# A change to a kernel

A Trainium2 kernel in raw Bass. Each change is traced through the code before it is run; then its result is given, and at the end why.

## The inputs

From the reference program:

~~~python
D_MODEL = 1024
BATCH = 1
SEQ = 512
DEPTH = 1
CHUNK = 64
BAND_CHUNKS = 9
ATTN_HEADS = 8
HEAD_DIM = 64
ATTN_WIDTH = ATTN_HEADS * HEAD_DIM
POOL_WINDOWS = (2, 4, 8, 16)
POOL_GROUPS = len(POOL_WINDOWS)
POOL_WIDTH = D_MODEL // 2
POOL_GROUP_DIM = POOL_WIDTH // POOL_GROUPS
MAX_REL_DIST = 256
N_REL = 2 * MAX_REL_DIST + 1
D_FF = 2816
CONV_WIDTH = 3
N_BRANCH = 2
IN_WIDTH = 3 * ATTN_WIDTH + POOL_WIDTH + N_BRANCH * D_MODEL
EPS = 1e-6
D_MIX = D_MODEL
D_PLE = 256
DA = D_MIX // 2
HA = 4
DA_V = DA // HA
DA_QK = DA_V // 2
DB = D_MIX - DA
HB = 16
DB_H = DB // HB
D_IN = 3 * DA + 3 * DB
GRID_W = 64
WIN_R = 8
WIN_C = 16
Q_COLS = 16
K_COLS = 32
ROPE_THETA = 10000.0
Q_BLOCK = 128
NEG = -1e30
N_GROUPS = 4
EXPERTS_PER_GROUP = 8
N_EXPERTS = N_GROUPS * EXPERTS_PER_GROUP
TOP_K = 2
D_EXPERT = 512
MOE_BLOCK = 128
_drawn_inputs = setup_inputs
def setup_inputs(seed=0):
    out = dict(first_inputs(seed))
    for name, value in second_inputs(seed + 1).items():
        if name != "x":
            out[name + "_2"] = value
    return out
def setup_inputs(seed=0):
    import zlib
    import numpy as np
    out = dict(_drawn_inputs(seed))
    spreads = {}
    factors = {'b_gate': 7.363,
     'rel_bias': 3.162,
     'conv_b': 3.314,
     'g_mix_2': 3.873,
     'g_qa_2': 4.955,
     'g_ka_2': 4.646,
     'lam_q1_2': 3.019,
     'g_sub_2': 5.012,
     'g_qb_2': 8.0,
     'g_kb_2': 8.0,
     'rpb_2': 5.716,
     'g_ffn_2': 3.219,
     'g_plg_2': 32.985,
     'g_ple_2': 35.725}
    for name, (base, spread) in spreads.items():
        noise = np.random.default_rng([zlib.crc32(name.encode()), seed]).standard_normal(out[name].shape)
        drawn = base * np.exp(spread * noise) if base else spread * noise
        out[name] = __import__('jax').numpy.asarray(drawn.astype(out[name].dtype))
    for name, factor in factors.items():
        out[name] = (out[name] * factor).astype(out[name].dtype)
    return out
~~~

## The kernel

This version passes the check below. Parts that the changes do not touch are left out, as marked.

~~~python
from collections import deque
from contextlib import ExitStack
import numpy as np
import concourse.bass as bass
from concourse import mybir
F32 = mybir.dt.float32
F32R = mybir.dt.float32r
I32 = mybir.dt.int32
ACT = mybir.ActivationFunctionType
ALU = mybir.AluOpType
AX = mybir.AxisListType.X
NTOK, D = 512, 1024
TT, KD = 4, 8
UNIT = 2048
NS = 4
NSPLIT = 3
# ... lines 17 to 19 left out
R0 = HT0 + 8192
# ... lines 21 to 29 left out
LAM0 = 0.8 - 0.6 * float(np.exp(0.0))
KB = [0, 8, 24, 32]
# ... lines 32 to 54 left out
def ffn_order():
    steps = [([0, 1, 2], [0, 1])]
    for n in range(1, 5):
# ... lines 58 to 64 stand in the diff
        keys += [("ap", i), ("ga", i), ("gb", i)]
    keys += [("wo", i) for i in range(4)]
# ... lines 67 to 82 left out
def stagger(count, steps, gap=3):
    for n in range(gap * (count - 1) + steps):
        for t in range(count):
            if 0 <= n - gap * t < steps:
                yield t, n - gap * t
class Psum:
    def __init__(self):
        self.filled, self.emptied, self.at, self.turn = [0] * 8, [0] * 8, {}, 0
    def put(self, key, banks=range(8), counted=True):
        b = banks[self.turn % len(banks)]
        self.turn += 1
        self.at[key] = (b, self.filled[b], self.emptied[b])
        self.filled[b] += counted
        self.emptied[b] += 1
class Steps:
    def __init__(self, sem):
        self.sem, self.n = sem, 0
    def mark(self, ins):
        ins.then_inc(self.sem, 1)
        self.n += 1
def build(nc, x_d, wd, w1_d, w3_d, w2_d, cols_d, rows_d, cst_d, wr_d, wpg_d, pT_d, tb_d, nb_d, out_d):
    with ExitStack() as ctx:
        def sb(name, shape, dt=F32):
            return ctx.enter_context(nc.sbuf_tensor(name, shape, dt))
        def sem(name):
            return ctx.enter_context(nc.semaphore(name))
        X = sb("X", [128, TT, D])
        cols = sb("cols", [128, NCOLS])
        rows = sb("rows", [128, NROWS])
        rowb = sb("rowb", [128, D])
# ... lines 113 to 120 left out
        def overlay(name, o, *shape, dt=F32R):
            with ExitStack() as s:
                if o:
                    s.enter_context(nc.sbuf_tensor(name + "_before", [128, o], F32))
                return s.enter_context(nc.sbuf_tensor(name, [128, *shape], dt))
# ... lines 126 to 131 stand in the diff
        ST = [overlay(f"ST{i}", A0 + 10240 + 512 * i, NTOK) for i in range(6)]
        YH, YL = ([overlay(f"{n}{i}", A0 + 13312 + o + 2048 * i, D) for i in range(3)] for n, o in (("YH", 0), ("YL", 1024)))
        PH, PL = ([overlay(f"{n}{i}", A0 + 14336 + o + 4096 * i, UNIT) for i in range(2)]
# ... lines 135 to 140 left out
        def col(name, i=0, n=1):
            o = COLS[name][0]
            return cols[:, o + i:o + i + n]
# ... lines 144 to 149 left out
        ident = con("ident")
        iota = con("iota")
        def mem(o, *shape):
            n = int(np.prod(shape))
            assert o + n <= M_SZ, (o, shape)
            v = M[:, o:o + n]
            if len(shape) == 2:
                v = v.rearrange("p (a b) -> p a b", a=shape[0])
            if len(shape) == 3:
                v = v.rearrange("p (a b c) -> p a b c", a=shape[0], b=shape[1])
            return v
        def region(o, *shape):
            return mem(R0 + o, *shape)
# ... lines 163 to 165 left out
        def stat(n=1):
            a = st[:, o_st[0]:o_st[0] + n]
            o_st[0] += n
            assert o_st[0] <= 1760
            return a
# ... lines 171 to 179 left out
        act_own, dve_own, pool_own = (Steps(sem(n)) for n in ("act_own", "dve_own", "pool_own"))
        n_sqrt, n_scaled, n_hi, n_keep_hi, n_keep_lo = (
            sem(n) for n in ("n_sqrt", "n_scaled", "n_hi", "n_keep_hi", "n_keep_lo"))
# ... lines 183 to 185 left out
        a_neg, a_exp, a_norm, a_pv, ya_hi = (sem(n) for n in ("a_neg", "a_exp", "a_norm", "a_pv", "ya_hi"))
# ... lines 187 to 193 stand in the diff
        o_sq, o_ms, o_sqrt, o_norm, o_hi = (sem(n) for n in ("o_sq", "o_ms", "o_sqrt", "o_norm", "o_hi"))
# ... lines 195 to 199 left out
        ps = Psum()
        six = range(6)
# ... lines 202 to 257 left out
        WOVEN = [(("h", 2 + n // 4, n % 4), j) for n in range(8) for j in range(2)] + [(("vb", f), j) for f in range(4) for j in range(2)]
        woven_by = [min(len(WOVEN), (3 * i + 4) // 2) for i in range(len(DIF) + 3)]
# ... lines 260 to 267 stand in the diff
                ps.put(("ds", i, 1), range(4))
# ... lines 269 to 273 left out
            if i in TURN_AT:
                for t in range(TT):
# ... lines 276 to 292 stand in the diff
                ps.put(("no", (i - 3) // 4), [6 + (i - 3) // 4 % 2], counted=False)
            if 2 <= i <= len(NBR) + 1:
# ... lines 295 to 304 left out
        for key in ("rlt", "rk"):
# ... lines 306 to 360 left out
        def claim(e, key):
            b, _, emptied = ps.at[key]
            if emptied:
                e.wait_ge(out_of[b], emptied)
            return bank[b], full[b]
        def filled(e, key):
            b, n, _ = ps.at[key]
            e.wait_ge(full[b], n + 1)
            return bank[b], out_of[b]
        def held(key):
            b = ps.at[key][0]
            return bank[b], out_of[b]
        def fills_of(key):
            return full[ps.at[key][0]]
        def taken(e, key):
            b, _, n = ps.at[key]
            e.wait_ge(out_of[b], n + 1)
        keys, NDENSE = unit_order()
        unit = {key: n for n, key in enumerate(keys)}
# ... lines 380 to 389 left out
        slot_of, slot_round, slot_after, last_in = {}, {}, {}, {}
        for n in range(NDENSE):
            b = n % NS if n < TWO else (n - TWO) % 2
# ... lines 393 to 400 stand in the diff
                n = to_place.popleft()
                slot_of[n], slot_after[n] = open_slots.popleft()
                slot_round[n] = rounds[slot_of[n]]
# ... lines 404 to 435 left out
        for g, (_, u) in enumerate(QK):
# ... lines 437 to 441 left out
        for key in [("in", 4), ("wo", 0), ("in2", 0), ("in2", 2), ("in2", 4)]:
# ... lines 443 to 459 left out
        def unit_read(e, key):
            by = read_by[key]
            if isinstance(by, int):
                e.wait_ge(w_used, by)
            else:
                b, n, _ = ps.at[by]
# ... lines 466 to 472 stand in the diff
        def split_bufs(n):
            if n < NDENSE:
                return w_hi[SPLIT_BUF[n]], w_lo[SPLIT_BUF[n]]
            return PH[plg_split[n] % 2], PL[plg_split[n] % 2]
        def split_act(e, n):
            hi, _ = split_bufs(n)
            unit_ready(e, n)
            e.activation(hi[:, :], slots[slot_of[n]], ACT.Copy).then_inc(split_hi_done, 1)
        def split_dve(e, n):
            hi, lo = split_bufs(n)
            e.wait_ge(split_hi_done, split_index(n) + 1)
            e.tensor_tensor(lo[:, :], slots[slot_of[n]], hi[:, :], ALU.subtract).then_inc(split_lo_done, 1)
        def next_split_act(e, key):
            unit_read(e, key)
            split_act(e, unit[key] + NSPLIT)
        def next_split_dve(e, key):
            split_dve(e, unit[key] + NSPLIT)
        def split_ready(e, key):
            e.wait_ge(split_lo_done, split_index(unit[key]) + 1)
        def parts(key, k):
            hi, lo = split_bufs(unit[key])
            return (v[:, :].rearrange("p (k n) -> p k n", k=k) for v in (hi, lo))
# ... lines 495 to 501 stand in the diff
        NORM_N = (0, 4, 8, None, 12)
        NORM_ST = [[[stat(), stat(), stat()] for _ in range(TT)] for _ in range(5)]
        eps = con("eps")
        def norm_xs(R, t):
            return NORM_XS[R][t % len(NORM_XS[R])]
        def ht_place(t, h):
            return slice(None), slice(4 * h, 4 * h + 4), slice(t * 128, (t + 1) * 128)
        def load_gain(e, R):
            o = BIG[GAIN_OF[R]]
            e.dma_start(GAIN[R][:, :], rows_d[:, o:o + D].to_broadcast([128, D])).then_inc(d_gain, 16)
        def norm_act(e, R, t, s):
            ss, sq, r = NORM_ST[R][t]
            if s == 0:
# ... lines 515 to 517 left out
                if R in (1, 2):
                    e.wait_ge(xadd, 4 * (R - 1) + t + 1)
# ... lines 520 to 524 left out
                e.activation(sq, ss, ACT.Sqrt, scale=1.0 / D, bias=eps).then_inc(n_sqrt, 1)
            if s == 3 and R != 3:
                for h in range(2):
                    b, _ = filled(e, ("n", R, t, h))
                    e.activation(HTH[ht_place(t, h)], b[:, :].rearrange("p (k n) -> p k n", k=4), ACT.Copy).then_inc(n_hi, 1)
# ... lines 530 to 546 stand in the diff
                                       op1=ALU.mult).then_inc(n_scaled, 1)
            if s == 4 and R != 3:
                for h in range(2):
                    b, empties = held(("n", R, t, h))
                    e.wait_ge(n_hi, 2 * (NORM_N[R] + t) + h + 1)
                    e.tensor_tensor(HTL[ht_place(t, h)], b[:, :].rearrange("p (k n) -> p k n", k=4), HTH[ht_place(t, h)],
                                    ALU.subtract).then_inc(empties, 1)
# ... lines 554 to 563 stand in the diff
                b, fills = claim(e, ("n", R, t, h))
                for k in range(4):
                    at = (4 * h + k) * 128
                    m = e.transpose(b[:, k * 128:(k + 1) * 128], norm_xs(R, t)[:, at:at + 128], ident)
                m.then_inc(fills, 1)
# ... lines 569 to 591 left out
        def res_dve(e, Q, t, s):
# ... lines 593 to 601 left out
            if s == 0 and Q == 1:
                for h in range(2):
                    at = slice(h * 512, (h + 1) * 512)
# ... lines 605 to 624 left out
        def gemm3_T(e, key, n0, out, fills, hi, lo, k0=0):
# ... lines 626 to 631 left out
        ht = [[v[:, k, :] for k in range(KD)] for v in (HTH, HTL)]
# ... lines 633 to 661 left out
        def evac_act(e, dst, key, scale=None):
            b, empties = filled(e, key)
            e.activation(dst, b[:, :], ACT.Copy, **({} if scale is None else {"scale": scale})).then_inc(empties, 1)
        def evac_dve(e, dst, key, scale=None):
            b, empties = filled(e, key)
            if scale is None:
                e.tensor_copy(dst, b[:, :]).then_inc(empties, 1)
            else:
                e.tensor_scalar(dst, b[:, :], scale, None, ALU.mult).then_inc(empties, 1)
        def load_dense(e, n):
            if slot_after[n] is not None:
                e.wait_ge(split_lo_done, slot_after[n] + 1)
            e.dma_start(slots[slot_of[n]], source(keys[n])).then_inc(w_ready[slot_of[n]], 16)
# ... lines 675 to 681 left out
        def load_row(e, name):
            o = BIG[name]
            e.dma_start(rowb[:, :], rows_d[:, o:o + D].to_broadcast([128, D])).then_inc(d_rowb, 16)
# ... lines 685 to 1137 left out
        QN = [region(10240 + 512 * i, 512) for i in range(5)]
        QB = [region(12288 + 512 * i, 512) for i in range(3)] + [rowb[:, 512 * i:512 * i + 512] for i in range(2)]
        T1 = [region(6144 + 512 * i, 512) for i in range(2)]
        T2 = [region(7168 + 512 * i, 512) for i in range(2)]
        QK_ST = [[stat(8) for _ in range(3)] for x in range(8)]
        QB_ST = [[stat(64) for _ in range(3)] for G in (2, 3)]
        ROPE = [rowb[:, 512 * i:512 * i + 512].rearrange("p (i t d) -> p i t d", i=2, t=TT) for i in range(2)]
        SPL = [SPLIT0 + 2 * UNIT * i for i in range(3)]
        vbJ, Vj = mem(SPL[0], 4, 4, 256), mem(SPL[1], 8, 512)
# ... lines 1147 to 1248 left out
        def qk_scale_dve(e, x):
            G, t = x // 4, x % 4
            ss, sq, r = QK_ST[x]
# ... lines 1252 to 1291 left out
        def qb_place(G, t):
# ... lines 1293 to 1307 stand in the diff
                e.wait_ge(h_rope, 8)
                for x in range(8):
                    filled(e, ("ht", x // 4, x % 4))
            if n >= 5:
                filled(e, ("ht", 2 + (n - 5) // 4, (n - 5) % 4))
# ... lines 1313 to 1318 stand in the diff
            e.wait_ge(h_sq, 9 + n)
            ss = QB_ST[G - 2][0]
            e.tensor_reduce(ss[:, 16 * t:16 * t + 16], SQ[0].rearrange("p (h d) -> p h d", h=16), AX, ALU.add).then_inc(h_ms, 1)
        def qb_root_act(e, G):
            ss, sq, r = QB_ST[G - 2]
            e.wait_ge(h_ms, 4 * G + 4)
            e.activation(sq, ss, ACT.Sqrt, scale=1.0 / 32, bias=eps).then_inc(h_sqrt, 1)
        def qb_scale_dve(e, G):
            ss, sq, r = QB_ST[G - 2]
            e.wait_ge(h_sqrt, 8 + G - 1)
            dve_own.mark(e.reciprocal(r, sq))
            e.wait_ge(dve_own.sem, dve_own.n)
            for t in range(TT):
                taken(e, ("h", G, t))
                q3 = qb_place(G, t).rearrange("p (h d) -> p h d", h=16)
                e.tensor_tensor(q3, q3, r[:, 16 * t:16 * t + 16].unsqueeze(2).to_broadcast([128, 16, 32]), ALU.mult).then_inc(h_qn, 1)
        OR = region(10240, 4, 512)
# ... lines 1336 to 1338 left out
        QM = [region(2048 * i, 4, 512) for i in range(2)]
        NB = [mem(SPL[2], 4, 3, 256), mem(2 * UNIT, 4, 3, 256)]
        lam = stat(6)
# ... lines 1342 to 1347 stand in the diff
            unit_read(e, ("in2", 11))
            load_nb(e, 0)
        def spread(e, hg):
            for hh in range(4):
                src = qbT[32 * hh:32 * hh + 32, hg, :].rearrange("p (r j c) -> p j r c", j=4, c=16)
                dst = QM[hg % 2][32 * hh:32 * hh + 32, hh, :].rearrange("p (j r c) -> p j r c", j=4, c=16)
                e.tensor_copy(dst, src).then_inc(q_spread, 1)
            e.wait_ge(q_spread, 4 * hg + 4)
# ... lines 1356 to 1364 left out
        def dif_pe(e):
            for i in range(len(DIF) + 3):
# ... lines 1367 to 1388 left out
                if i >= 3:
# ... lines 1390 to 1393 left out
                    if qt == 0:
                        claim(e, ("do", h))
                    taken(e, ("dt", i - 3))
                    for k in range(4):
# ... lines 1398 to 1416 stand in the diff
                        e.wait_ge(d_mx, 2 * i + s + 1)
# ... lines 1418 to 1421 left out
                        b, empties = held(("ds", i, s))
                        e.activation(E[i % 3], b[:, :], ACT.Exp, bias=nm[:, s:s + 1], accum_out=rs[:, s:s + 1]).then_inc(empties, 1)
                if 2 <= i <= len(DIF) + 1:
# ... lines 1425 to 1437 stand in the diff
                if i >= 3 and DIF[i - 3][1] == 3:
                    h = DIF[i - 3][0]
# ... lines 1440 to 1450 stand in the diff
                                       lam[:, i:i + 1]).then_inc(lam_dot, 1)
            e.wait_ge(lam_exp, 1)
# ... lines 1453 to 1458 stand in the diff
                    for s in range(2):
                        b, _ = filled(e, ("ds", i, s))
                        e.tensor_reduce(nm[:, s:s + 1], b[:, :], AX, ALU.max, negate=True).then_inc(d_mx, 1)
                if 1 <= i <= len(DIF):
# ... lines 1463 to 1470 left out
                    dve_own.mark(e.tensor_scalar(E2[j % 3], E2[j % 3], rr[:, 2:3], None, ALU.mult))
# ... lines 1472 to 1485 stand in the diff
                    b, empties = held(("do", h))
                    e.tensor_copy(OR[:, :, h * 128:(h + 1) * 128],
# ... lines 1488 to 1500 stand in the diff
        catR = [v[:, :, :].rearrange("p f (r c) -> p f r c", c=64) for v in (HTH, HTL)]
        def nbr_sp(e):
            taken(e, ("do", 3))
            load_nb(e, 1)
            for hg in (2, 3):
                load_dense(e, NDENSE - 4 + hg)
                for hp in range(2):
                    taken(e, ("ns", 4 * hg - 5, hp))
                load_nb(e, hg)
        def nbr_pool(e):
            for hg in (2, 3):
# ... lines 1512 to 1537 stand in the diff
                        for f in range(4):
                            taken(e, ("oa", f))
                    b, fills = claim(e, ("o2a", t, h))
                    split_ready(e, ("out2", 2 * h))
                    gemm3_rows(e, ("out2", 2 * h), 0, t, b).then_inc(fills, 1)
                if i >= 3:
                    hg, j = NBR[i - 3]
# ... lines 1545 to 1558 left out
                if 2 <= i <= len(NBR) + 1:
                    e.wait_ge(n_norm, i - 1)
                    for half in range(2):
                        b, fills = claim(e, ("nt", i - 2, half))
                        for g in range(4):
# ... lines 1564 to 1569 stand in the diff
            if i >= 3:
# ... lines 1571 to 1574 left out
        def nbr_act(e):
            taken(e, ("do", 3))
# ... lines 1577 to 1599 stand in the diff
                    for jj in range(4):
                        b, _ = held(("no", hg))
                        e.activation(catR[0][:, 4 + hg, :, 16 * jj:16 * jj + 16],
                                     b[:, jj * 128:(jj + 1) * 128].rearrange("p (r c) -> p r c", c=16),
                                     ACT.Copy).then_inc(no_hi, 1)
# ... lines 1605 to 1612 left out
        def nbr_score_dve(e, i):
            hg, j = NBR[i]
            mx, nm, rs, rr = NBR_ST[i]
            jt = (0, 1, 1, 2)[j]
            e.wait_ge(d_nb[hg % 2], 16 * (hg // 2 + 1))
# ... lines 1618 to 1625 left out
            for hp in range(2):
# ... lines 1627 to 1648 stand in the diff
                    e.wait_ge(n_exp, 4 * i)
# ... lines 1650 to 1666 stand in the diff
                    hg = NBR[i - 3][0]
                    e.wait_ge(no_hi, 4 * hg + 4)
# ... lines 1669 to 1674 left out
        def out2_pe(e):
            for hg in range(4):
                taken(e, ("no", hg))
            for t in range(TT):
                for h in range(2):
                    split_ready(e, ("out2", 2 * h + 1))
                    b, fills = claim(e, ("o2", t, h))
# ... lines 1682 to 1694 stand in the diff
            e.tensor_tensor(dst, b[:, :], dst, ALU.add).then_inc(empties, 1)
        def out2_dve(e):
# ... lines 1697 to 1703 stand in the diff
                norm_dve(e, 3, t, s)
        def out2_pool(e):
# ... lines 1706 to 1713 stand in the diff
                if before == "nbr":
                    taken(e, ("ns", len(NBR) - 1, 1))
                    e.wait_ge(n_exp, 4 * len(NBR))
                    e.wait_ge(n_pv, len(NBR))
# ... lines 1718 to 1749 left out
        def route_logits_pe(e, t):
            if t == 0:
                e.wait_ge(d_wr, 16)
            b, fills = claim(e, ("rl", t))
            for h in range(2):
                taken(e, ("n", 3, t, h))
            for k in range(KD):
                m = e.matmul(b[0:36, 0:128], wr[:, k, :], XNT[:, k, t * 128:(t + 1) * 128], start=(k == 0), stop=(k == KD - 1))
            m.then_inc(fills, 1)
# ... lines 1759 to 1868 left out
        PL_ST = [[stat(2), stat(), stat(), stat(), stat()] for _ in range(TT)]
# ... lines 1870 to 1998 left out
        def moe_dve(e):
            for what, i, *half in MOE:
# ... lines 2001 to 2030 left out
                if what == "second":
                    for h in range(2):
                        b, empties = held(("y2", i, h))
                        at = slice(None), slice(h * 512, (h + 1) * 512)
# ... lines 2035 to 2037 left out
                if what == "scatter":
                    for t in (2 * half[0], 2 * half[0] + 1):
                        for h in range(2):
                            dst = X[:, t, h * 512:(h + 1) * 512]
# ... lines 2042 to 2049 left out
        def ple_dve(e, t):
            ss2, ss, ms, sq, r = PL_ST[t]
# ... lines 2052 to 2054 left out
            e.tensor_scalar(ms, ss, 1.0 / D, EPS, ALU.mult, ALU.add).then_inc(pl_ms, 1)
# ... lines 2056 to 2058 left out
            for h in range(2):
                b, empties = held(("pl", t, h))
# ... lines 2061 to 2068 stand in the diff
                    if i == 0:
                        e.wait_ge(rt_w32, 1)
# ... lines 2071 to 2224 left out
        sem(n) for n in ("o_init", "o_load", "o_own", "o_sel", "o_gath", "o_xe", "o_hid", "o_silu", "o_hd", "o_turn", "o_hT",
                         "o_second", "o_y", "o_scat", "o_add"))
# ... lines 2227 to 2234 left out
        for w, src in zip((wA, wB, wC), w_d):
# ... lines 2236 to 2242 left out
        for src, dst in ((RK, rc), (W32, wc)):
# ... lines 2244 to 2410 left out
def kernel(**inputs):
# ... lines 2412 to 2415 left out
    for name, a in _layout({k: np.asarray(v) for k, v in inputs.items()}).items():
        a = np.ascontiguousarray(a)
        arrays[f"in_{name}"] = a
        args.append(nc.dram_tensor(f"in_{name}", a.shape, mybir.dt.from_np(a.dtype), kind="ExternalInput").ap())
# ... lines 2420 to 2423 left out
~~~

## The check

Each version is built for the chip and then run in the instruction-level simulator with its race detector on. The run must end, and the outputs must be finite and agree with the reference within bounds. A version can fail by a data race, a semaphore race, a deadlock, NaN or inf, wrong values, a read of memory that it has not written, or a refusal by the build. The simulator fills memory that was never written with NaN and refuses most reads of bytes that still belong to an earlier tile. The race detector takes semaphore waits and drains, with what follows from them, as order. Queue order serves between TensorE's matmuls and transposes, except in the row-tile case below; on another engine it does not order a compute instruction's write after an earlier compute instruction's read, whatever the distance. It also counts as data races, when nothing orders them, two engines on one PSUM bank and 32-partition quadrant, reads included; two matmuls from different row tiles of one tiling mode into one bank and quadrant; and two Pool instructions in which different Q7 cores both read or both write the same 16 partitions, the cores being counted from each operand's start partition. A wait on an engine's compute instruction covers its earlier compute instructions. Most reads of SBUF or PSUM bytes last written under another tensor's name are refused, padding included.

## Change 1, to the kernel above

~~~diff
--- before.py
+++ after.py
@@ -58,7 +58,7 @@
         steps.append(([2 * n + 1, 2 * n + 2], [2 * n, 2 * n + 1] if n < 4 else [8]))
     steps.append(([], [9, 10]))
     return steps
-OUT2 = (0, 2, 3, 1)
+OUT2 = (0, 2, 1, 3)
 def unit_order():
     keys = [("in", i) for i in range(8)]
     for i in range(4):
@@ -126,6 +126,8 @@
         HTH, HTL = overlay("HTH", HT0, KD, NTOK), overlay("HTL", HT0 + 4096, KD, NTOK)
         w_hi = [overlay(f"w_hi{i}", SPLIT0 + 2 * UNIT * i, UNIT) for i in range(NSPLIT)]
         w_lo = [overlay(f"w_lo{i}", SPLIT0 + 2 * UNIT * i + UNIT, UNIT) for i in range(NSPLIT)]
+        w_hi.append(overlay("w_hi3", R0, UNIT))
+        w_lo.append(overlay("w_lo3", R0 + 6144, UNIT))
         AH, AL = overlay("AH", R0, NATILE, NTOK), overlay("AL", R0 + NATILE * NTOK, NATILE, NTOK)
         XSH, XSL = overlay("XSH", A0, TT, D), overlay("XSL", A0 + 4096, TT, D)
         S = overlay("S", A0 + 8192, TT, 4 * C)
@@ -187,7 +189,7 @@
         mixed, mt_hi, mt_lo = sem("mixed"), sem("mt_hi"), sem("mt_lo")
         f_c1, f_gelu, f_prod, f_hi, f_lo = (sem(n) for n in ("f_c1", "f_gelu", "f_prod", "f_hi", "f_lo"))
         h_sq, h_ms, h_sqrt, h_rope, h_qn = (sem(n) for n in ("h_sq", "h_ms", "h_sqrt", "h_rope", "h_qn"))
-        gq_done, lam_dot, lam_exp = sem("gq_done"), sem("lam_dot"), sem("lam_exp")
+        gq_done, gs_done, lam_dot, lam_exp = sem("gq_done"), sem("gs_done"), sem("lam_dot"), sem("lam_exp")
         d_mx, d_w, d_pv = sem("d_mx"), sem("d_w"), sem("d_pv")
         q_spread, n_neg, n_exp, n_norm, n_pv, no_hi = (
             sem(n) for n in ("q_spread", "n_neg", "n_exp", "n_norm", "n_pv", "no_hi"))
@@ -260,8 +262,9 @@
         WOVEN_AT = [WOVEN[woven_by[i - 1] if i else 0:woven_by[i]] for i in range(len(DIF) + 3)]
         DONE_AT = [[key for key, j in at if j] for at in WOVEN_AT]
         done_in = {key: i for i, at in enumerate(DONE_AT) for key in at}
-        TURN_AT = {done_in["h", G, 3] + 2: G for G in (2, 3)}
-        VJ_AT = {16: range(0, 3), 17: range(3, 6), 18: range(6, 8)}
+        ROOT_AT, TURN_AT = {5: 2, 13: 3}, {6: 2, 16: 3}
+        SPLIT_AT = {5: 6, 8: 7, 11: 8}
+        OA_EARLY, NBR_FROM = {17: 0, 18: 1}, 17
         for i in range(len(DIF) + 3):
             if i < len(DIF):
                 ps.put(("ds", i, 0), range(4))
@@ -276,17 +279,23 @@
                     ps.put(("ht", TURN_AT[i], t), range(4))
             if i >= 3 and (i - 3) % 4 == 0:
                 ps.put(("do", (i - 3) // 4), [6 + (i - 3) // 4 % 2], counted=False)
-            for v in VJ_AT.get(i, ()):
-                ps.put(("vj", v), (4, 5))
+            if i in OA_EARLY:
+                ps.put(("oa", OA_EARLY[i]), (4, 5))
+            if i == NBR_FROM:
+                for hp in range(2):
+                    ps.put(("ns", 0, hp), range(4))
         NBR = [(hg, j) for hg in range(4) for j in range(4)]
-        OA_AT = {1: (0, 1), 2: (2, 3)}
-        O2A_AT = {i: (n % 4, n // 4) for n, i in enumerate((3, 5, 6, 8, 10, 12, 13, 15))}
+        OA_AT = {0: 2, 2: 3}
+        VJ_AT = {0: range(0, 4), 1: range(4, 8)}
+        O2A_AT = {i: (n % 4, n // 4) for n, i in enumerate((4, 6, 8, 10, 14, 16, 17, 18))}
         for i in range(len(NBR) + 3):
-            if i < len(NBR):
+            if 0 < i < len(NBR):
                 for hp in range(2):
                     ps.put(("ns", i, hp), six)
-            for h in OA_AT.get(i, ()):
-                ps.put(("oa", h), six)
+            for v in VJ_AT.get(i, ()):
+                ps.put(("vj", v), six)
+            if i in OA_AT:
+                ps.put(("oa", OA_AT[i]), six)
             if i in O2A_AT:
                 ps.put(("o2a", *O2A_AT[i]), six)
             if i >= 3 and (i - 3) % 4 == 0:
@@ -393,8 +402,8 @@
             slot_of[n], slot_round[n], slot_after[n] = b, rounds[b], last_in.get(b)
             rounds[b] += 1
             last_in[b] = n
-        open_slots = deque([(slot_of[n], n) for n in (NDENSE - 2, NDENSE - 1)] + [(i, "nbr") for i in (2, 3, 7, 9, 10, 11, 6)]
-                           + [(i, "out2") for i in (8, 4, 5)])
+        open_slots = deque([(slot_of[n], n) for n in (NDENSE - 2, NDENSE - 1)] + [(i, "nbr") for i in (2, 3, 9, 11, 6)]
+                           + [(i, "out2") for i in (7, 10, 8, 4, 5)])
         to_place = deque(range(NDENSE, len(keys)))
         def place():
             while open_slots and to_place:
@@ -466,7 +475,7 @@
                 e.wait_ge(full[b], n + 1)
         def unit_ready(e, n):
             e.wait_ge(w_ready[slot_of[n]], 16 * (slot_round[n] + 1))
-        SPLIT_BUF = [n % NSPLIT for n in range(69)] + [0, 0, 2, 0]
+        SPLIT_BUF = [n % NSPLIT for n in range(69)] + [0, 2, 0, 3]
         plg_split = {unit["plg", i]: i for i in range(4)}
         def split_index(n):
             return n if n < NDENSE else NDENSE + plg_split[n]
@@ -495,7 +504,7 @@
         FACC = region(6144, 4, 1024)
         XNT = area(8192, 8, 512)
         NORM_XS = ([region(8256 + 1024 * i, 1024) for i in range(4)], [region(1024 * i, 1024) for i in range(4)],
-                   [FACC[:, t, :] for t in range(TT)], [region(o, 1024) for o in (5120, 8192, 9216)],
+                   [FACC[:, t, :] for t in range(TT)], [*(region(o, 1024) for o in (5120, 8192, 9216)), rowb[:, :]],
                    [area(1024 * i, 1024) for i in range(3)])
         GAIN = (region(4096, 1024), region(4096, 1024), region(12288, 1024), region(12288, 1024), rowb)
         GAIN_OF = ("mix_pre", "ffn_pre", "mix2", "ffn2", "plg")
@@ -530,17 +539,13 @@
             if s == 3 and R == 3:
                 b, empties = filled(e, ("n", 3, t, 0))
                 e.activation(XNT[ht_place(t, 0)], b[:, :].rearrange("p (k n) -> p k n", k=4), ACT.Copy).then_inc(empties, 1)
-                filled(e, ("o2", 3, 1))
-                e.activation(XSH[:, t, :], norm_xs(R, t), ACT.Copy).then_inc(n_keep_hi, 1)
         def norm_dve(e, R, t, s):
             ss, sq, r = NORM_ST[R][t]
             if s == 1:
                 e.wait_ge(n_sqrt, 4 * R + t + 1)
                 dve_own.mark(e.reciprocal(r, sq))
                 e.wait_ge(d_gain, 16 * (R + 1))
-                if t == 3 and R == 3:
-                    e.wait_ge(n_keep_lo, 1)
-                if t == 3 and R in (3, 4):
+                if t == 3 and R == 4:
                     filled(e, ("n", R, 0, 1))
                 e.wait_ge(dve_own.sem, dve_own.n)
                 e.scalar_tensor_tensor(out=norm_xs(R, t), in0=X[:, t, :], scalar=r, in1=GAIN[R][:, :], op0=ALU.mult,
@@ -554,10 +559,13 @@
             if s == 3 and R == 3:
                 b, empties = filled(e, ("n", 3, t, 1))
                 e.tensor_copy(XNT[ht_place(t, 1)], b[:, :].rearrange("p (k n) -> p k n", k=4)).then_inc(empties, 1)
-        def keep_pool(e, t, s):
-            if s == 4:
-                e.wait_ge(n_keep_hi, t + 1)
-                e.tensor_tensor(XSL[:, t, :], norm_xs(3, t), XSH[:, t, :], ALU.subtract).then_inc(n_keep_lo, 1)
+        def keep_act(e, t):
+            e.wait_ge(n_scaled, 4 * 3 + t + 1)
+            filled(e, ("o2", 3, 1))
+            e.activation(XSH[:, t, :], norm_xs(3, t), ACT.Copy).then_inc(n_keep_hi, 1)
+        def keep_pool(e, t):
+            e.wait_ge(n_keep_hi, t + 1)
+            e.tensor_tensor(XSL[:, t, :], norm_xs(3, t), XSH[:, t, :], ALU.subtract).then_inc(n_keep_lo, 1)
         def norm_pe(e, R, t):
             e.wait_ge(n_scaled, 4 * R + t + 1)
             for h in range(2):
@@ -1293,15 +1301,6 @@
             return QB[(4 * (G - 2) + t) % 5]
         def woven_act(e, key):
             b, empties = filled(e, key)
-            if key[0] == "vb":
-                f = key[1]
-                if f == 0:
-                    unit_read(e, ("in2", 9))
-                b4 = b[:, :].rearrange("p (r c) -> p r c", c=64)
-                for j in range(4):
-                    a = e.activation(vbJ[:, f, j, :].rearrange("p (r c) -> p r c", c=32), b4[:, :, KB[j]:KB[j] + 32], ACT.Copy)
-                a.then_inc(empties, 1)
-                return
             _, G, t = key
             n = 4 * (G - 2) + t
             if n == 0:
@@ -1313,6 +1312,22 @@
             e.wait_ge(h_ms, 8 + n)
             e.activation(SQ[0], b[:, :], ACT.Square).then_inc(h_sq, 1)
             e.activation(qb_place(G, t), b[:, :], ACT.Copy).then_inc(empties, 1)
+        def vb_parts(e, key):
+            b, empties = filled(e, key)
+            unit_read(e, ("in2", 9))
+            b4 = b[:, :].rearrange("p (r c) -> p r c", c=64)
+            for j in range(4):
+                yield vbJ[:, key[1], j, :].rearrange("p (r c) -> p r c", c=32), b4[:, :, KB[j]:KB[j] + 32], j == 3, empties
+        def vb_act(e, key):
+            for dst, src, last, empties in vb_parts(e, key):
+                a = e.activation(dst, src, ACT.Copy)
+                if last:
+                    a.then_inc(empties, 1)
+        def vb_dve(e, key):
+            for dst, src, last, empties in vb_parts(e, key):
+                a = e.tensor_copy(dst, src)
+                if last:
+                    a.then_inc(empties, 1)
         def woven_dve(e, key):
             _, G, t = key
             n = 4 * (G - 2) + t
@@ -1342,6 +1357,7 @@
         lam_t = [stat(64), stat(64)]
         DIF_ST = [[stat(2), stat(2), stat(3)] for _ in DIF]
         OA_ST = [stat(16) for _ in range(3)]
+        gs_ = stat()
         def load_nb(e, hg):
             e.dma_start(NB[hg % 2], nb_d[hg, :, :].rearrange("p (h j k) -> p h j k", h=4, j=3)).then_inc(d_nb[hg % 2], 16)
         def dif_sp(e):
@@ -1398,19 +1414,50 @@
                         m = e.matmul(held(("do", h))[0][:, qt * 128:(qt + 1) * 128], WT[(i - 3) % 3][:, k * 128:(k + 1) * 128],
                                      Va[:, k, h * 128:(h + 1) * 128], start=(k == 0), stop=(k == 3))
                     m.then_inc(d_pv, 1)
-                for v in VJ_AT.get(i, ()):
-                    b, fills = claim(e, ("vj", v))
-                    if v == 0:
-                        for f in range(4):
-                            taken(e, ("vb", f))
-                    for f in range(4):
-                        m = e.transpose(b[:, f * 128:(f + 1) * 128], vbJ[:, f, v // 2, v % 2 * 128:(v % 2 + 1) * 128], ident)
-                    m.then_inc(fills, 1)
+                if i in OA_EARLY:
+                    oa_pe(e, OA_EARLY[i])
+                if i == NBR_FROM:
+                    nbr_scores_pe(e, 0)
+        def oa_pe(e, h):
+            b, fills = claim(e, ("oa", h))
+            e.wait_ge(o_norm, h + 1)
+            for t in range(TT):
+                m = e.transpose(b[:, t * 128:(t + 1) * 128], OR[:, t, h * 128:(h + 1) * 128], ident)
+            m.then_inc(fills, 1)
+        def oa_root_act(e, hs):
+            ss, sd, r = OA_ST
+            at = slice(4 * hs[0], 4 * hs[-1] + 4)
+            e.wait_ge(o_ms, hs[-1] + 1)
+            e.activation(sd[:, at], ss[:, at], ACT.Sqrt, scale=1.0 / 128, bias=eps).then_inc(o_sqrt, 1)
+        def oa_scale_dve(e, n, hs):
+            ss, sd, r = OA_ST
+            at = slice(4 * hs[0], 4 * hs[-1] + 4)
+            e.wait_ge(o_sqrt, n + 1)
+            dve_own.mark(e.reciprocal(r[:, at], sd[:, at]))
+            for h in hs:
+                taken(e, ("do", h))
+            e.wait_ge(dve_own.sem, dve_own.n)
+            for h in hs:
+                o3 = OR[:, :, h * 128:(h + 1) * 128]
+                e.tensor_tensor(o3, o3, r[:, 4 * h:4 * h + 4].unsqueeze(2).to_broadcast([128, 4, 128]), ALU.mult).then_inc(o_norm, 1)
+        def oa_hi_act(e, h):
+            b, _ = filled(e, ("oa", h))
+            if h == 0:
+                filled(e, ("vb", 3))
+                e.wait_ge(gs_done, 1)
+            e.activation(HTH[:, h, :], b[:, :], ACT.Copy, scale=gs_).then_inc(o_hi, 1)
+        def oa_lo_dve(e, h):
+            b, empties = held(("oa", h))
+            e.wait_ge(o_hi, h + 1)
+            e.scalar_tensor_tensor(out=HTL[:, h, :], in0=b[:, :], scalar=gs_, in1=HTH[:, h, :], op0=ALU.mult,
+                                   op1=ALU.subtract).then_inc(empties, 1)
         def dif_act(e):
             e.wait_ge(lam_dot, 2)
             e.activation(lam[:, 2:4], lam[:, 0:2], ACT.Exp).then_inc(lam_exp, 1)
             e.wait_ge(split_lo_done, TWO)
             for i in range(len(DIF) + 3):
+                if i == 5:
+                    next_split_act(e, ("in2", SPLIT_AT[i]))
                 if i < len(DIF):
                     nm, rs, rr = DIF_ST[i]
                     for s, E in enumerate((E1, E2)):
@@ -1425,13 +1472,15 @@
                     if i >= 5:
                         e.wait_ge(d_pv, i - 4)
                     evac_act(e, WT[(i - 2) % 3], ("dt", i - 2))
-                for G in (2, 3):
-                    if i == done_in["h", G, 3] + 1:
-                        for u in ((6, 7), (8,))[G - 2]:
-                            next_split_act(e, ("in2", u))
-                        qb_root_act(e, G)
+                if i in ROOT_AT:
+                    qb_root_act(e, ROOT_AT[i])
                 for key in DONE_AT[i]:
-                    woven_act(e, key)
+                    if key[0] == "h":
+                        woven_act(e, key)
+                    elif key[1] % 2 == 0:
+                        vb_act(e, key)
+                if i in SPLIT_AT and i > 5:
+                    next_split_act(e, ("in2", SPLIT_AT[i]))
                 if i in TURN_AT:
                     for t in range(TT):
                         qk_turn_act(e, 4 * TURN_AT[i] + t)
@@ -1440,11 +1489,12 @@
                     e.wait_ge(d_pv, i - 2)
                     e.wait_ge(o_ms, h)
                     e.activation(SQ[1], held(("do", h))[0][:, :], ACT.Square).then_inc(o_sq, 1)
-                for v in VJ_AT.get(i, ()):
-                    if v % 2 == 0:
-                        evac_act(e, Vj[:, v, :], ("vj", v))
-            filled(e, ("vj", 7))
-            split_act(e, unit["out2", 0])
+                if i == 16:
+                    oa_root_act(e, (0, 1, 2))
+                if i == 18:
+                    oa_root_act(e, (3,))
+                if i in OA_EARLY:
+                    oa_hi_act(e, OA_EARLY[i])
         def dif_dve(e):
             for i, (a_, b_) in enumerate((("lq1", "lk1"), ("lq2", "lk2"))):
                 e.tensor_tensor_reduce(lam_t[i], row(a_), row(b_), 1.0, 0.0, ALU.mult, ALU.add,
@@ -1453,6 +1503,7 @@
             dve_own.mark(e.tensor_tensor(lam[:, 4:5], lam[:, 2:3], lam[:, 3:4], ALU.subtract))
             e.wait_ge(dve_own.sem, dve_own.n)
             dve_own.mark(e.tensor_scalar(lam[:, 5:6], lam[:, 4:5], LAM0, None, ALU.add))
+            e.tensor_scalar(gs_, col("g_sub"), 1.0 - LAM0, None, ALU.mult).then_inc(gs_done, 1)
             for i in range(len(DIF) + 3):
                 if i < len(DIF):
                     nm, rs, rr = DIF_ST[i]
@@ -1472,14 +1523,17 @@
                     e.wait_ge(dve_own.sem, dve_own.n)
                     e.scalar_tensor_tensor(out=E1[j % 3], in0=E1[j % 3], scalar=rr[:, 0:1], in1=E2[j % 3], op0=ALU.mult,
                                            op1=ALU.subtract).then_inc(d_w, 1)
-                for G in (2, 3):
-                    if i == done_in["h", G, 3] + 1:
-                        for u in ((6, 7), (8,))[G - 2]:
-                            next_split_dve(e, ("in2", u))
-                        qb_scale_dve(e, G)
+                if i in SPLIT_AT:
+                    next_split_dve(e, ("in2", SPLIT_AT[i]))
+                if i in ROOT_AT:
+                    qb_scale_dve(e, ROOT_AT[i])
                 for key in DONE_AT[i]:
                     if key[0] == "h":
                         woven_dve(e, key)
+                    elif key[1] % 2:
+                        vb_dve(e, key)
+                if i == 16:
+                    oa_scale_dve(e, 0, (0, 1, 2))
                 if i >= 3 and DIF[i - 3][1] == 3:
                     h = DIF[i - 3][0]
                     e.wait_ge(o_sq, h + 1)
@@ -1488,13 +1542,12 @@
                                   b[:, :].rearrange("p (q d) -> p q d", q=4)).then_inc(empties, 1)
                     e.tensor_reduce(OA_ST[0][:, 4 * h:4 * h + 4], SQ[1].rearrange("p (q d) -> p q d", q=4), AX,
                                     ALU.add).then_inc(o_ms, 1)
-                for v in VJ_AT.get(i, ()):
-                    if v % 2:
-                        evac_dve(e, Vj[:, v, :], ("vj", v))
-            split_dve(e, unit["out2", 0])
-        gs_ = stat()
-        N_SC = [mem(3 * UNIT + 1024, 4, 256), region(4096, 4, 256)]
-        N_P = [region(5120, 4, 256), region(12288, 4, 256), rowb[:, :].rearrange("p (a b) -> p a b", a=4)]
+                if i == 18:
+                    oa_scale_dve(e, 1, (3,))
+                if i in OA_EARLY:
+                    oa_lo_dve(e, OA_EARLY[i])
+        N_SC = [region(12288, 4, 256), region(4096, 4, 256)]
+        N_P = [rowb[:, :].rearrange("p (a b) -> p a b", a=4), region(5120, 4, 256), mem(3 * UNIT + 1024, 4, 256)]
         N_PT = [spare[:, :].rearrange("p (a b) -> p a b", a=8), region(10240, 8, 128)]
         NBR_ST = [[stat(4) for _ in range(4)] for _ in NBR]
         k4 = kbT.rearrange("p f (r c) -> p f r c", c=64)
@@ -1512,26 +1565,32 @@
                 for hp in range(2):
                     filled(e, ("ns", 4 * hg - 5, hp))
                 spread(e, hg)
+        def nbr_scores_pe(e, i):
+            hg, j = NBR[i]
+            e.wait_ge(q_spread, 4 * hg + 4)
+            if i == 0:
+                for t in range(TT):
+                    taken(e, ("ht", 3, t))
+            for hp in range(2):
+                b, fills = claim(e, ("ns", i, hp))
+                for hh in (2 * hp, 2 * hp + 1):
+                    m = e.matmul(b[:, hh % 2 * 256:hh % 2 * 256 + 256], QM[hg % 2][:, hh, 128 * j:128 * j + 128],
+                                 k4[:, hg, :, KB[j]:KB[j] + 32], start=True, stop=True)
+                m.then_inc(fills, 1)
         def nbr_pe(e):
             for i in range(len(NBR) + 3):
-                if i < len(NBR):
-                    hg, j = NBR[i]
-                    e.wait_ge(q_spread, 4 * hg + 4)
-                    if i == 0:
-                        for t in range(TT):
-                            taken(e, ("ht", 3, t))
-                    for hp in range(2):
-                        b, fills = claim(e, ("ns", i, hp))
-                        for hh in (2 * hp, 2 * hp + 1):
-                            m = e.matmul(b[:, hh % 2 * 256:hh % 2 * 256 + 256], QM[hg % 2][:, hh, 128 * j:128 * j + 128],
-                                         k4[:, hg, :, KB[j]:KB[j] + 32], start=True, stop=True)
-                        m.then_inc(fills, 1)
-                for h in OA_AT.get(i, ()):
-                    b, fills = claim(e, ("oa", h))
-                    e.wait_ge(o_norm, h + 1)
-                    for t in range(TT):
-                        m = e.transpose(b[:, t * 128:(t + 1) * 128], OR[:, t, h * 128:(h + 1) * 128], ident)
+                if 0 < i < len(NBR):
+                    nbr_scores_pe(e, i)
+                for v in VJ_AT.get(i, ()):
+                    b, fills = claim(e, ("vj", v))
+                    if v == 0:
+                        for f in range(4):
+                            taken(e, ("vb", f))
+                    for f in range(4):
+                        m = e.transpose(b[:, f * 128:(f + 1) * 128], vbJ[:, f, v // 2, v % 2 * 128:(v % 2 + 1) * 128], ident)
                     m.then_inc(fills, 1)
+                if i in OA_AT:
+                    oa_pe(e, OA_AT[i])
                 if i in O2A_AT:
                     t, h = O2A_AT[i]
                     if t == h == 0:
@@ -1564,6 +1623,7 @@
                             m = e.transpose(b[:, g * 128:(g + 1) * 128], N_P[(i - 2) % 3][:, g, half * 128:(half + 1) * 128],
                                             ident)
                         m.then_inc(fills, 1)
+        O2_SPLIT = {2: 0, 12: 2, 13: 1, 15: 3}
         def nbr_exp_act(e, i):
             mx, nm, rs, rr = NBR_ST[i]
             e.wait_ge(n_neg, i + 1)
@@ -1577,23 +1637,19 @@
             for i in range(len(NBR) + 3):
                 if i < len(NBR):
                     nbr_exp_act(e, i)
-                if i == 0:
-                    ss, sd, r = OA_ST
-                    e.wait_ge(o_ms, 4)
-                    e.activation(sd, ss, ACT.Sqrt, scale=1.0 / 128, bias=eps).then_inc(o_sqrt, 1)
-                for h in OA_AT.get(i, ()):
-                    b, _ = filled(e, ("oa", h))
-                    e.activation(HTH[:, h, :], b[:, :], ACT.Copy, scale=gs_).then_inc(o_hi, 1)
-                if i == 9:
-                    unit_read(e, ("out2", 0))
-                    split_act(e, unit["out2", 2])
-                if i == 14:
-                    taken(e, ("ns", 11, 0))
-                    taken(e, ("ns", 11, 1))
-                    split_act(e, unit["out2", 3])
-                if i == len(NBR) + 1:
-                    unit_read(e, ("out2", 2))
-                    split_act(e, unit["out2", 1])
+                for v in VJ_AT.get(i, ()):
+                    if v % 2 == 0:
+                        evac_act(e, Vj[:, v, :], ("vj", v))
+                if i in OA_AT:
+                    oa_hi_act(e, OA_AT[i])
+                if i in O2_SPLIT:
+                    filled(e, {2: ("vj", 7), 12: ("ns", 11, 1), 13: ("o2a", 3, 0), 15: ("ns", 11, 1)}[i])
+                    if i >= 12:
+                        for hp in range(2):
+                            taken(e, ("ns", 11, hp))
+                    if i == 15:
+                        e.wait_ge(q_spread, 16)
+                    split_act(e, unit["out2", O2_SPLIT[i]])
                 if i >= 3 and NBR[i - 3][1] == 3:
                     hg = NBR[i - 3][0]
                     e.wait_ge(n_pv, i - 2)
@@ -1627,22 +1683,9 @@
                 taken(e, ("ns", i, hp))
             e.tensor_scalar(nm, mx, -1.0, None, ALU.mult).then_inc(n_neg, 1)
         def nbr_dve(e):
-            dve_own.mark(e.tensor_scalar(gs_, col("g_sub"), 1.0 - LAM0, None, ALU.mult))
-            taken(e, ("do", 3))
             for i in range(len(NBR) + 3):
                 if i < len(NBR):
                     nbr_score_dve(e, i)
-                if i == 0:
-                    ss, sd, r = OA_ST
-                    e.wait_ge(o_sqrt, 1)
-                    dve_own.mark(e.reciprocal(r, sd))
-                    for h in range(4):
-                        taken(e, ("do", h))
-                    e.wait_ge(dve_own.sem, dve_own.n)
-                    for h in range(4):
-                        o3 = OR[:, :, h * 128:(h + 1) * 128]
-                        e.tensor_tensor(o3, o3, r[:, 4 * h:4 * h + 4].unsqueeze(2).to_broadcast([128, 4, 128]),
-                                        ALU.mult).then_inc(o_norm, 1)
                 if 1 <= i <= len(NBR):
                     mx, nm, rs, rr = NBR_ST[i - 1]
                     P = N_P[(i - 1) % 3]
@@ -1650,17 +1693,13 @@
                     dve_own.mark(e.reciprocal(rr, rs))
                     e.wait_ge(dve_own.sem, dve_own.n)
                     e.tensor_tensor(P, P, rr.unsqueeze(2).to_broadcast([128, 4, 256]), ALU.mult).then_inc(n_norm, 1)
-                for h in OA_AT.get(i, ()):
-                    b, empties = held(("oa", h))
-                    e.wait_ge(o_hi, h + 1)
-                    e.scalar_tensor_tensor(out=HTL[:, h, :], in0=b[:, :], scalar=gs_, in1=HTH[:, h, :], op0=ALU.mult,
-                                           op1=ALU.subtract).then_inc(empties, 1)
-                if i == 9:
-                    split_dve(e, unit["out2", 2])
-                if i == 14:
-                    split_dve(e, unit["out2", 3])
-                if i == len(NBR) + 1:
-                    split_dve(e, unit["out2", 1])
+                for v in VJ_AT.get(i, ()):
+                    if v % 2:
+                        evac_dve(e, Vj[:, v, :], ("vj", v))
+                if i in OA_AT:
+                    oa_lo_dve(e, OA_AT[i])
+                if i in O2_SPLIT:
+                    split_dve(e, unit["out2", O2_SPLIT[i]])
                 if i in O2A_AT:
                     out2_add(e, "o2a", *O2A_AT[i])
                 if i >= 3 and NBR[i - 3][1] == 3:
@@ -1682,13 +1721,19 @@
                     gemm3_rows(e, ("out2", 2 * h + 1), 4, t, b).then_inc(fills, 1)
                 if t == 2:
                     norm_pe(e, 3, 0)
-            for t in range(1, TT):
-                norm_pe(e, 3, t)
-                route_logits_pe(e, t - 1)
-            route_logits_pe(e, 3)
+            norm_pe(e, 3, 1)
+            norm_pe(e, 3, 2)
+            for t in range(2):
+                route_logits_pe(e, t)
+            norm_pe(e, 3, 3)
+            for t in range(2, TT):
+                route_logits_pe(e, t)
+        NORM3 = [(0, 0), (0, 1), (1, 0), (1, 1), (0, 3), (2, 0), (2, 1), (1, 3), (3, 0), (2, 3), (3, 1), (3, 3)]
         def out2_act(e):
-            for t, s in stagger(TT, 5, 3):
+            for t, s in NORM3:
                 norm_act(e, 3, t, s)
+            for t in range(TT):
+                keep_act(e, t)
         def out2_add(e, name, t, h):
             dst = X[:, t, h * 512:(h + 1) * 512]
             b, empties = filled(e, (name, t, h))
@@ -1697,7 +1742,7 @@
             for t in range(TT):
                 for h in range(2):
                     taken(e, ("o2a", t, h))
-            for t, s in stagger(TT, 5, 3):
+            for t, s in NORM3:
                 if s == 0:
                     for h in range(2):
                         out2_add(e, "o2", t, h)
@@ -1706,8 +1751,11 @@
             taken(e, ("no", 3))
             e.wait_ge(n_pv, len(NBR))
             load_gain(e, 3)
-            for t, s in stagger(TT, 5, 3):
-                keep_pool(e, t, s)
+            for t in range(TT):
+                keep_pool(e, t)
+            for h in range(2):
+                filled(e, ("n", 3, 3, h))
+            load_row(e, "ple")
         def expert_loads(e):
             for n in range(NDENSE, len(keys)):
                 before = slot_after[n]
@@ -2061,8 +2109,6 @@
                 e.scalar_tensor_tensor(out=PN[:, t, h * 512:(h + 1) * 512], in0=b[:, :], scalar=r,
                                        in1=rowb[:, h * 512:(h + 1) * 512], op0=ALU.mult, op1=ALU.mult).then_inc(empties, 1)
         def moe_pool(e):
-            e.wait_ge(h_rope, 8)
-            load_row(e, "ple")
             for what, i, *half in MOE:
                 if what == "gather":
                     e.wait_ge(m_s, i + 1)
~~~

### Trace

1. The diff, in order.
- `OUT2` becomes (0, 2, 1, 3).
- `w_hi3`/`w_lo3` are overlaid at R0 and R0+6144, 2048 columns each.
- Semaphore `gs_done` is new.
- The PSUM `put` order changes: `oa` 0 and 1 and `ns` 0 move into the dif loop, and `vj` moves into the nbr loop.
- `open_slots` is reordered, and `SPLIT_BUF` now ends [0, 2, 0, 3].
- `NORM_XS[3]` gains `rowb`.
- `keep_act`/`keep_pool` are separated from the norm.
- `vb` evacuation is shared by ACT and DVE.
- `oa` helpers are added, and `N_SC` and `N_P` move.
- `O2_SPLIT = {2: 0, 12: 2, 13: 1, 15: 3}` replaces the split after the dif loop and those at 9, 14 and `len(NBR) + 1`.
- The out2 order is now `NORM3`, and the "ple" `load_row` moves to `out2_pool`.

2. Early `oa` chain: can `oa_pe(0)` at i=17 be starved? It waits `o_norm` 1, from `oa_scale_dve(e, 0, (0, 1, 2))` at DVE i=16. That waits `o_sqrt` 1, from ACT i=16, which waits `o_ms` 3. With `DIF[i - 3][1] == 3`, head 2 is reduced at i=14, which is earlier. Head 3 is reduced at i=18 before `oa_scale_dve(e, 1, (3,))`, and ACT's Square at 18 precedes its root. The chain runs forward. `gs_` is written by DVE with `gs_done`; ACT waits for it, and DVE's own later use follows `o_hi`, which followed that wait.

3. HTH: is its old content still being read when `oa_hi_act(0)` overwrites it? `filled(e, ("vb", 3))` waits for the last woven product on PE, which covers the earlier matmuls. That closes it, and HTL is written only after `o_hi`.

4. `N_SC[0]` at region 12288 and `N_P[0]` on `rowb` lie over QB places. The last readers of QB are the `ht` transposes at i=16. `ns` 0 is issued on PE at i=17 after them. The score step takes `ns` 0, and exp waits `n_neg`, so both writes follow the transposes.

5. `N_PT[1]` at region 10240 overlaps OR, last read by `oa` 3 on PE at nbr i=2. Its first fill comes from `nt` 1 at i=3, later on PE. Waiting for that fill covers the OR read.

6. Split buffers. Unit indices: `SPLIT_BUF` has 69+4 = 73 entries, so NDENSE is 73 and the out2 units in `OUT2` order are 69 (out2 0), 70 (out2 2), 71 (out2 1) and 72 (out2 3). The split sequence 0, 2, 1, 3 matches `split_index(n) = n`. Buffer 0 at i=2 waits `vj` 7, the last vbJ read. Buffer 2 at i=12 overlies NB[0], last used by hg 2, and both `ns` 11 halves are taken. Buffer 0 again at i=13 waits `("o2a", 3, 0)`, issued at i=10. `w_hi3` covers QM[0], last read by `ns` 11 and covered at i=15. The buffers hold.

7. Slots: do the weights arrive, and does anything else depend on these splits? Dense units past TWO use `b = (n - TWO) % 2`, with `slot_after[n] = last_in.get(b)`. The wait `split_lo_done, TWO` at the dif start, followed by three dif splits and four out2 splits, places TWO well before 70. So `slot_after[71]` = 69 and `slot_after[72]` = 70. `load_dense` does `e.wait_ge(split_lo_done, slot_after[n] + 1)`.

8. `nbr_sp` is unchanged: `for hg in (2, 3): load_dense(e, NDENSE - 4 + hg)`, then the `taken(e, ("ns", 4 * hg - 5, hp))` pair, then `load_nb(e, hg)`.
- First trip, hg=2: `load_dense(71)` waits `split_lo_done` >= 70, which is the split of 69 at nbr i=2. It then takes `ns` 3 and loads NB for hg 2, needed at i=8. Fine.
- Second trip, hg=3: `load_dense(72)` waits `split_lo_done` >= 71, which is the lo split of unit 70, out2 2. `load_nb(e, 3)` stands behind that wait on the same queue.

9. Who supplies 71? In `nbr_dve`, `split_dve(e, unit["out2", O2_SPLIT[i]])` for out2 2 runs at i=12. The same trip begins with `nbr_score_dve(e, 12)`. NBR[12] is (3, 0), so that call waits `e.wait_ge(d_nb[hg % 2], 16 * (hg // 2 + 1))`, which is `d_nb[1]` >= 32. Only `load_nb(1)` (16) and `load_nb(3)` (another 16) raise `d_nb[1]`.

10. Could another load or split break this loop? `split_lo_done` rises once per split in unit order. After out2 0 at i=2 it stands at 70, and no split sits between i=3 and i=11. ACT cannot run ahead usefully either: its hi split at i=12 follows `nbr_exp_act(12)`, which waits `n_neg` 13 from score 12, and the lo split is DVE's anyway. `load_nb` for hg 3 is printed nowhere else. The old split at i=9 made 71 arrive before score 12; the new position reverses that. The cycle is: SP waits for the lo split of 70, that split sits behind score 12 on DVE, score 12 waits for NB[1]'s second load, and that load sits behind SP's wait.

11. Later place: `out2_pool` ends with `keep_pool(3)`, a Pool read of `rowb` through `norm_xs(3, 3)`, then `load_row(e, "ple")`, a DMA write of `rowb`. The waits between cover PE's transposes, and `n_keep_hi` covers ACT's read. `n_keep_lo` is not waited on, so Pool's own read is not ordered before the DMA write. This looks like a race, but it lies in out2, beyond the neighbourhood loop.

12. Ranking: the wait cycle at nbr i=12 is certain on every schedule and comes before the `rowb` reload can be reached. The forecast is that the run stops with SP on `split_lo_done` 71 and DVE on `d_nb[1]` 32. The unseen parts of `unit_order` matter only if out2 were not the last four units, and the `SPLIT_BUF` tail and the split order speak against that.

Verdict before the run: it deadlocks (chance of passing: 3 in 100).

### Result

The version deadlocked.

~~~text
DeadlockException: Deadlock detected!
simulate(): machine quiescent with 5 timeline(s) still parked — deadlock:
  Core 0: SP waits for DVE, DVE waits for SP.
  The program has branches, so an instruction said to be still to come may never run.
  Core 0: SP is stuck at I-206 (DMACopy, kernel.py:682): split_lo_done (Sem130) is 70 and must be >= 71. DVE I-4360 (TensorTensor, kernel.py:493) would add 1, but comes 13 instructions after I-4344, where DVE is stuck; 6 more instructions would add to it.
  Core 0: DVE is stuck at I-4344 (EventSemaphore, just before kernel.py:1678): d_nb1 (Sem145) is 16 and must be >= 32. SP I-209 (DMACopy, kernel.py:1362) would add 16, but comes 2 instructions after I-206, where SP is stuck.
  Core 0: PE is stuck at I-10336 (EventSemaphore, just before kernel.py:1613): out_of5 (Sem113) is 48 and must be >= 49. ACT I-2282 (Activation, kernel.py:1667) would add 1, but comes 9 instructions after I-2270, where ACT is stuck; 35 more instructions would add to it.
  Core 0: PL is stuck at I-887 (EventSemaphore, just before kernel.py:520): out_of7 (Sem115) is 28 and must be >= 29. ACT I-2406 (Activation, kernel.py:2024) would add 1, but comes 90 instructions after I-2270, where ACT is stuck; 31 more instructions would add to it.
  Core 0: ACT is stuck at I-2270 (EventSemaphore, just before kernel.py:1633): n_neg (Sem191) is 12 and must be >= 13. DVE I-4354 (TensorScalarPtr, kernel.py:1684) would add 1, but comes 10 instructions after I-4344, where DVE is stuck; 3 more instructions would add to it.
~~~

## Trying a fix

Steps 8 to 10 found this cycle: SP holds `load_dense` of unit 72 at `split_lo_done` 70 of 71, and DVE holds score 12 at `d_nb1` 16 of 32. Loading the band first frees score 12. Step 11's `rowb` reload separately needs a wait for `n_keep_lo` 4.

~~~diff
--- before.py
+++ after.py
@@ -1557,8 +1557,8 @@
             load_nb(e, 1)
             for hg in (2, 3):
-                load_dense(e, NDENSE - 4 + hg)
                 for hp in range(2):
                     taken(e, ("ns", 4 * hg - 5, hp))
                 load_nb(e, hg)
+                load_dense(e, NDENSE - 4 + hg)
         def nbr_pool(e):
             for hg in (2, 3):
@@ -1756,4 +1756,5 @@
             for h in range(2):
                 filled(e, ("n", 3, 3, h))
+            e.wait_ge(n_keep_lo, 4)
             load_row(e, "ple")
         def expert_loads(e):
~~~

`load_nb(3)` now waits only for `ns` 7, so score 12 can run and the split of 70 releases unit 72 before its split at i=15. Unit 71 is queued after `ns` 3, well before i=13. The four `keep_pool` increments reach 4 before the reload and nothing circular feeds them. The remaining risk is a fault hidden behind the deadlock, in the new slot order or in the late PSUM order around `NORM3`, whose placement lines are not printed. Chance of passing: 72 in 100.

The patched version passed the check.

The run confirms that the deadlock is gone. It does not prove the `n_keep_lo` hunk alone, and the patched version was not run on a chip. The patch cures the cycle. "Waits only for `ns` 7" is too strong: `load_dense` of unit 71, with its wait for 70, still stands ahead of `load_nb(3)` on SP. Swapping the hg=3 trip alone would do. The patch gives up starting unit 71's load before both `ns` 3 takes.

## Why change 1 failed

A wait on a queue also holds everything queued behind it, so a load must not stand behind a wait for a producer that can itself run only after that load. The rule comes from the code's waits and queue order. In the passing kernel the split at `if i == 9` preceded the score. A chip would hang as well: the debugging page of the Trainium skill counts an unsatisfiable set of semaphore waits among the causes of hangs.

The `rowb` rule is the check's: queue order outside TensorE does not order a write after an earlier compute instruction's read. Before the change `NORM_XS[3]` did not use `rowb`.

The trace in hindsight. The forecast was right, and by the real cause. Steps 8 to 10 decided it, and they hold. Steps 6 and 7 inferred the unit numbers and `slot_after` with `unit_order` partly left out; the printed 70 and 71 support them.

The hazard in step 11 lay behind the deadlock, so the failing run never reached it, and no run tested it alone. The patched version waits for `n_keep_lo` before the "ple" reload, so its pass does not show whether the check would have reported that race.

To carry over. When a change delays a split or other producer to a later loop trip, find every load that waits for it, then check whether anything queued behind that load is needed before the delayed producer can run.
